# Two-layer hybrid: attention, recurrence, state-space scan, and routed experts

A Trainium2 kernel in raw Bass, and a series of changes to it. Each change is traced through the code, then its result is given.

The kernel runs two layers over 256 tokens: a mixer with rotary attention, a gated recurrence and a state-space branch, then routed experts processed in pairs. Each engine has its own instruction stream with its own `Fori(0, DEPTH)` loop; the sync queue streams weights into a ring and an arena, the tensor engine multiplies into PSUM, and the scalar and vector engines evacuate and transform. Ordering is by explicit semaphores: inside an engine, `after` counts `dve_step`, `act_step` or `pool_step` and waits for its own count, and between engines named semaphores carry each hand-over. Semaphores made by `lsem` are cleared by the gpsimd engine in each layer once `router_over` reaches 3, and it then raises `cleared` so that the next layer starts from zero. Before the layer loop the vector engine turns the positions into reduced angles, and inside the loop, in each layer, the scalar engine takes their `Sin` into the rotary tables `rsn` and `rc`.

## The inputs

The reference program's inputs, by name, type and shape:

~~~text
x: float32 [1, 256, 1024]
positions: int32 [1, 256]
mix_norm_g: float32 [2, 1024]
w_in: float32 [2, 1024, 6144]
conv_w: float32 [2, 4, 512]
conv_b: float32 [2, 512]
rg_wa: float32 [2, 8, 64, 64]
rg_ba: float32 [2, 512]
rg_wx: float32 [2, 8, 64, 64]
rg_bx: float32 [2, 512]
rg_lambda: float32 [2, 512]
lam_q1: float32 [2, 64]
lam_k1: float32 [2, 64]
lam_q2: float32 [2, 64]
lam_k2: float32 [2, 64]
subln_g: float32 [2, 128]
ssm_lambda_re: float32 [2, 32, 64]
ssm_lambda_im: float32 [2, 32, 64]
ssm_b_re: float32 [2, 32, 64, 16]
ssm_b_im: float32 [2, 32, 64, 16]
ssm_c_re: float32 [2, 32, 16, 64]
ssm_c_im: float32 [2, 32, 16, 64]
ssm_d: float32 [2, 32, 16]
ssm_log_dt: float32 [2, 32]
ssm_glu_w: float32 [2, 512, 512]
ssm_glu_b: float32 [2, 512]
proj_rnn: float32 [2, 512, 1024]
proj_attn: float32 [2, 512, 1024]
proj_ssm: float32 [2, 512, 1024]
w_out: float32 [2, 1024, 1024]
ffn_norm_g: float32 [2, 1024]
router_coarse_w: float32 [2, 1024, 4]
router_coarse_b: float32 [2, 4]
router_fine_w: float32 [2, 1024, 32]
router_fine_b: float32 [2, 32]
expert_w1: float32 [2, 4, 8, 1024, 512]
expert_w3: float32 [2, 4, 8, 1024, 512]
expert_w2: float32 [2, 4, 8, 512, 1024]
final_norm_g: float32 [1024]
~~~

## The kernel

This version passes the check below. Parts that the changes do not touch are left out, as marked.

~~~python
from contextlib import ExitStack
import concourse.bass as bass
from concourse import mybir
F32 = mybir.dt.float32
I32 = mybir.dt.int32
ALU = mybir.AluOpType
ACT = mybir.ActivationFunctionType
AX = mybir.AxisListType.X
ds = bass.ds
P = 128
DEPTH = 2
D = 1024
KD = D // P
SEQ = 256
TT = SEQ // P
W = 512
KW = W // P
GATE0 = 6 * W
HEADS = 4
HD = 64
HALF = HD // 2
JT = 16
NS = 64
GI = 16
NEXP = 32
PAIRS = NEXP // 2
SLOTS = 64
FF = 512
MAX_PASSES = SEQ // SLOTS
UNITS = 6
PAIR_UNITS = 12
UNIT = 2048
MIX_UNITS = 36
MIX_FILLS = MIX_UNITS // UNITS
C_ID, C_TRI, C_MASK, C_I64, C_I32, C_FREQ, C_LINIT, C_ONEM, C_I32M = 0, 128, 256, 384, 448, 480, 512, 514, 516
C_COLS = 548
R_DT, R_RE, R_IM, R_MIXG, R_FFNG, R_CW, R_CB, R_BA, R_BX, R_LAM, R_D, R_GLUB, R_SUB = (
    0, 16, 32, 48, 56, 64, 80, 84, 88, 92, 96, 100, 104)
R_ROWS = 105
LATE = 7
EARLY = 4 * (12 - LATE) - 15
PROJ_UNIT, GLU_UNIT, OUT_UNIT = (24, 28, 30), 26, 32
PARAM_ROWS = (
# ... lines 44 to 46 left out
N_ROWS = 1 + len(PARAM_ROWS)
N_PARAMS = 32
A_SMALL = 52, 136
BU_BANK = (4, 6, 4, 6, 4, 4, 4, 4)
MAGIC = 12582912.0
INV_2PI = 0.15915494309189535
PI = 3.141592502593994
PI_2A, PI_2B, PI_2C = 6.28125, 0.0019350051879882812, 3.0199159819567e-07
def mixer_units():
    units = []
    for c in (0, 5, 2, 3, 1, 4):
        units += [("in", c * W, kh) for kh in range(2)]
    for c in range(6):
        units += [("in", GATE0 + c * W, kh) for kh in range(2)]
    units += [("proj", 0, h) for h in range(2)]
    units += [("glu", 0, 0), ("glu", 1, 0)]
    units += [("proj", b, h) for b in (1, 2) for h in range(2)]
    units += [("out", h, kh) for h in range(2) for kh in range(2)]
    assert len(units) == MIX_UNITS
    return units
def hybrid_kernel(nc, a, consts, out):
    ctx = ExitStack()
    with ctx:
        def sb(name, shape, dt=F32):
            return ctx.enter_context(nc.sbuf_tensor(name, shape, dt))
        def sem(name):
            return ctx.enter_context(nc.semaphore(name))
        ring = sb("ring", [P, UNITS, UNIT])
        cst = sb("cst", [P, C_COLS])
        x = sb("x", [P, TT, D])
        xT = sb("xT", [P, KD, SEQ])
# ... lines 78 to 82 left out
        xrT = sb("xrT", [P, KW, SEQ + 3])
        grT = flat_arena[:, 9216:9216 + KW * SEQ].rearrange("p (k s) -> p k s", k=KW)
        uT = flat_arena[:, 10240:10240 + KW * SEQ].rearrange("p (k s) -> p k s", k=KW)
        zT = flat_arena[:, 11264:11264 + KW * SEQ].rearrange("p (k s) -> p k s", k=KW)
        qT = sb("qT", [P, HEADS, SEQ])
        kT = sb("kT", [P, HEADS, SEQ])
        work = sb("work", [P, 4, 4 * SEQ])
        tcos = sb("tcos", [P, 4, SEQ])
        tsin = sb("tsin", [P, 4, SEQ])
        bcos = sb("bcos", [P, JT, 32])
        bsin = sb("bsin", [P, JT, 32])
        attn_e = sb("attn_e", [P, 2, 2, SEQ])
        attn_w = sb("attn_w", [P, SEQ])
        attn_wT = sb("attn_wT", [P, 2, P])
        attn_o = sb("attn_o", [P, TT, W])
        raw = sb("raw", [P, P])
        ldt = sb("ldt", [16, 2])
        col = sb("col", [P, P])
        lamv = sb("lamv", [P, 4, HD])
        rbias = sb("rbias", [P, 36])
        rw = sb("rw", [P, KD, 36])
        wa = sb("wa", [P, KW, P])
        wx = sb("wx", [P, KW, P])
        bnat = sb("bnat", [P, 2, JT, 2 * GI])
        bmat = sb("bmat", [P, 2, KW, P])
        cdup = sb("cdup", [P, 2, KW, P])
        ccoef = sb("ccoef", [P, 3, JT, 2 * GI])
        s5 = sb("s5", [P, 24, JT])
        pre = sb("pre", [P, JT, 8, 2])
        rc = sb("rc", [P, TT, HALF])
        rsn = sb("rsn", [P, TT, HALF])
        angles = sb("angles", [P, 2, TT, HALF])
        notreset = sb("notreset", [P, SEQ])
        small = sb("small", [P, 160])
        lg = sb("lg", [P, TT, 36])
        ro = sb("ro", [P, 6, TT, NEXP])
        rank = sb("rank", [P, TT, NEXP + 2])
        gate = sb("gate", [P, TT, NEXP + 2])
        passes = sb("passes", [P, 1], I32)
        passes_f = sb("passes_f", [P, 1])
        ones = sb("ones", [P, P])
        pos_i = sb("pos_i", [P, TT], I32)
        isreset = sb("isreset", [P, SEQ])
        ps = ctx.enter_context(nc.psum_tensor("ps", [P, 8, 512], F32))
        final_g = flat_arena[:, 0:D]
        mT = stage[:, :, :].rearrange("p t (k s) -> p (t k) s", s=SEQ)
        rotor_tmp = zT[:, 2:4, :]
        rms_row = sb("rms_row", [P, SEQ])
        ident = cst[:, C_ID:C_ID + P]
        xe = work[:, 0, :].rearrange("p (k s) -> p k s", k=KD)
        ye = work[:, 1, :]
        hid = work[:, 2, 0:FF]
        sil = work[:, 2, FF:2 * FF]
        hT = work[:, 3, 0:FF].rearrange("p (f s) -> p f s", f=4)
        pgT = work[:, 3, FF:FF + SEQ]
        onehot = attn_o[:, :, 0:P]
        weighted = attn_o[:, :, P:2 * P]
        ring_ready = [sem(f"ring_ready{i}") for i in range(PAIR_UNITS)]
        unit_used = [sem(f"unit_used{i}") for i in range(PAIR_UNITS)]
        rows_ready, params_ready = sem("rows_ready"), sem("params_ready")
        arena_free = sem("arena_free")
        rotor_base, rotor_ready, rotor_used = sem("rotor_base"), sem("rotor_ready"), sem("rotor_used")
        pool_step = sem("pool_step")
        paced = sem("paced")
        pos_ready = sem("pos_ready")
        zeroed = sem("zeroed")
        out_ready = sem("out_ready")
        stored = sem("stored")
        layer_sems = []
        def lsem(name):
            s = sem(name)
            layer_sems.append(s)
            return s
        router_over, cleared = sem("router_over"), sem("cleared")
        x_loaded = sem("x_loaded")
        blocks_zeroed = sem("blocks_zeroed")
        dve_step, act_step = lsem("dve_step"), lsem("act_step")
        dve_moe_step, act_moe_step = sem("dve_moe_step"), sem("act_moe_step")
        param_cols, col_copied = lsem("param_cols"), lsem("col_copied")
        raw_dt = lsem("raw_dt")
        b_turned, b_copied = lsem("b_turned"), lsem("b_copied")
        c_turned, c_copied = lsem("c_turned"), lsem("c_copied")
        ss_ready, var_ready, root_ready = lsem("ss_ready"), lsem("var_ready"), lsem("root_ready")
        x_turned, xT_ready, xn_ready = lsem("x_turned"), lsem("xT_ready"), lsem("xn_ready")
        chunk_out = lsem("chunk_out")
        late_done, late_out = lsem("late_done"), lsem("late_out")
        diag_ready, row_done = lsem("diag_ready"), lsem("row_done")
        turned, turn_copied = lsem("turned"), lsem("turn_copied")
        fn_asked, fn_served = lsem("fn_asked"), lsem("fn_served")
        sp_ready = lsem("sp_ready")
        conv_ready, rgate_done, rgate_out = lsem("conv_ready"), lsem("rgate_done"), lsem("rgate_out")
        rg_root, yrnn_ready = lsem("rg_root"), lsem("yrnn_ready")
        rope_ready = lsem("rope_ready")
        score_done, w_ready = lsem("score_done"), lsem("w_ready")
        prob_in, prob_ready = lsem("prob_in"), lsem("prob_ready")
        wT_done, wT_out, o_done, o_out = lsem("wT_done"), lsem("wT_out"), lsem("o_done"), lsem("o_out")
        o_normed, oT_done, oT_out = lsem("o_normed"), lsem("oT_done"), lsem("oT_out")
        bu_done, bu_read = lsem("bu_done"), lsem("bu_read")
        s_ready, y_done, y_read = lsem("s_ready"), lsem("y_done"), lsem("y_read")
        z_in, z_out, glu_out, yssm_ready = lsem("z_in"), lsem("z_out"), lsem("glu_out"), lsem("yssm_ready")
        proj_read = lsem("proj_read")
        res_read = lsem("res_read")
        logit_done, sel_ready, cum_done = lsem("logit_done"), lsem("sel_ready"), lsem("cum_done")
        blank_pair = lsem("blank_pair")
        passes_pe, passes_act, passes_sp = sem("passes_pe"), sem("passes_act"), sem("passes_sp")
        silu_out, hid_ready = sem("silu_out"), sem("hid_ready")
        hT_done, hT_out = sem("hT_done"), sem("hT_out")
        pgT_done, pgT_out = sem("pgT_done"), sem("pgT_out")
        gather_done, xe_out, onehot_ready, weighted_ready = (
            sem("gather_done"), sem("xe_out"), sem("onehot_ready"), sem("weighted_ready"))
        ye_out = sem("ye_out")
        scat_done, scat_read = sem("scat_done"), sem("scat_read")
        rank_moved, layer_out, final_g_ready = sem("rank_moved"), sem("layer_out"), sem("final_g_ready")
        angle_ready, sine_ready = sem("angle_ready"), lsem("sine_ready")
        final_in, final_out = sem("final_in"), sem("final_out")
        units = mixer_units()
        def unit(u):
            v = ring[:, u, :] if u < UNITS else arena[:, u - UNITS, :]
            return v.rearrange("p (k n) -> p k n", n=W)
        def mixer_fill(i, l, p0):
            return l * MIX_FILLS + p0 * PAIRS + i // UNITS
        def pair_fill(u, l, g):
            return (l + 1) * MIX_FILLS + g if u < UNITS else g
        def used_in_mixer(eng, i, l, p0):
            eng.wait_ge(unit_used[i % UNITS], mixer_fill(i, l, p0) + 2)
        def used_in_pair(eng, u, l, g):
            eng.wait_ge(unit_used[u], pair_fill(u, l, g) + 2)
        def doubling(eng, tc, tsn, n, power, t0, t1, j0, nj):
            er = pre[:, j0:j0 + nj, power, 0].unsqueeze(2).to_broadcast([P, nj, n])
            ei = pre[:, j0:j0 + nj, power, 1].unsqueeze(2).to_broadcast([P, nj, n])
            c, s = tc[:, :, 0:n], tsn[:, :, 0:n]
            yield eng.tensor_tensor(t0, c, er, ALU.mult)
            yield eng.tensor_tensor(t1, s, ei, ALU.mult)
            yield eng.tensor_tensor(tc[:, :, n:2 * n], t0, t1, ALU.subtract)
            yield eng.tensor_tensor(t0, c, ei, ALU.mult)
            yield eng.tensor_tensor(t1, s, er, ALU.mult)
            yield eng.tensor_tensor(tsn[:, :, n:2 * n], t0, t1, ALU.add)
        rotors = ((tcos[:, :, :], tsin[:, :, :]), tuple(stage[:, t, :].rearrange("p (j s) -> p j s", s=SEQ) for t in range(2)))
        block = ctx.enter_context(nc.Block())
        @block.gpsimd
        def _(pool):
            for v in (bnat, cdup, wa, wx):
                ins = pool.memset(v[:], 0.0)
            ins.then_inc(blocks_zeroed, 1)
            with pool.Fori(0, DEPTH) as l:
                steps = [0]
                def after(ins):
                    steps[0] += 1
                    ins.then_inc(pool_step, 1)
                    pool.wait_ge(pool_step, steps[0])
                pool.wait_ge(rotor_base, l + 1)
                for k in range(1, 4):
# ... lines 235 to 246 left out
                    pool.sem_inc(rotor_ready, 1)
                pool.sem_clear(pool_step)
                pool.wait_ge(router_over, 3)
                pool.sem_clear(router_over)
                for s in layer_sems:
                    pool.sem_clear(s)
                pool.sem_inc(cleared, 1)
        @block.sync
        def _(sp):
# ... lines 256 to 262 left out
            def one(ap, l):
                v = ap[ds(l, 1)]
                names = " ".join("bcdef"[:len(v.shape) - 1])
                return v.rearrange(f"a {names} -> (a {names.split()[0]}) {' '.join(names.split()[1:])}")
            sp.dma_start(cst[:, :], consts).then_inc(x_loaded, 16)
            sp.dma_start(x[:, :, :], a["x"].rearrange("b (t p) d -> (b p) t d", p=P)).then_inc(x_loaded, 16)
            with nc.allow_non_contiguous_dma(reason="one position per partition"):
                sp.dma_start(pos_i[:, :], a["positions"].rearrange("b (t p) -> (b p) t", p=P)).then_inc(pos_ready, 16)
            sp.dma_start(notreset[:, :].bitcast(I32), a["positions"].to_broadcast([P, SEQ])).then_inc(pos_ready, 16)
            sp.wait_ge(zeroed, 1)
            with sp.Fori(0, DEPTH) as l:
                p0 = sp.value_load(passes[0:1, 0:1], min_val=0, max_val=MAX_PASSES * DEPTH)
                loads = [0]
                def load(dst, src):
                    loads[0] += 1
                    sp.dma_start(dst, src).then_inc(params_ready, 16)
                def rows(r, name, n):
                    v = a[name][ds(l, 1)]
                    names = "b c d"[:2 * len(v.shape) - 3]
                    sp.dma_start(raw[r:r + n, :], v.rearrange(f"a {names} -> (a {names})").rearrange("(n p) -> n p", p=P))\
                      .then_inc(rows_ready, 16)
                def fill(u, before, src, hold=False):
                    sp.wait_ge(unit_used[u], before + 1)
                    if hold:
                        sp.sem_inc(paced, 1)
                    src = src.rearrange("a p k n -> (a p) k n")
                    sp.dma_start(unit(u)[:, 0:src.shape[1], :], src).then_inc(ring_ready[u], 16)
# ... lines 290 to 347 left out
                sp.wait_ge(passes_sp, 1)
                sp.sem_clear(passes_sp)
                p1 = sp.value_load(passes[0:1, 0:1], min_val=0, max_val=MAX_PASSES * DEPTH)
                with sp.If(p0 + 1 < p1):
# ... lines 352 to 360 left out
        def _(pe):
# ... lines 362 to 365 left out
            with pe.Fori(0, DEPTH) as l:
# ... lines 367 to 369 left out
                def turn_x(k0, k1):
                    for k in range(k0, k1):
                        for t in range(TT):
                            mm = pe.transpose(ps[:, k // 2, (k % 2) * SEQ + t * P:(k % 2) * SEQ + (t + 1) * P],
                                              x[:, t, k * P:(k + 1) * P], ident)
                    return mm
                def spread_rms(n):
                    pe.wait_ge(diag_ready, n)
                    pe.wait_ge(xe_out, (l + 1) + p0 * PAIRS)
                    pe.matmul(ps[:, 4, 0:SEQ], ones[:, :], attn_w[:, :], start=True, stop=True).then_inc(row_done, 1)
# ... lines 380 to 395 left out
                def unit_ready(i):
                    pe.wait_ge(ring_ready[i % UNITS], (mixer_fill(i, l, p0) + 1) * 16)
                def in_part(c, kh, t):
# ... lines 399 to 403 left out
                    for k in range(4):
                        kk = 4 * kh + k
                        mm = pe.matmul(ps[:, 2 * (c % 2) + t, :], xT[:, kk, t * P:(t + 1) * P], unit(i % UNITS)[:, k, :],
                                       start=(kk == 0), stop=(kk == KD - 1))
                    if t == TT - 1:
                        mm.then_inc(unit_used[i % UNITS], 1)
                def in_half(c, kh):
                    for t in range(TT):
                        in_part(c, kh, t)
                def weights_first(bank, wt, m, k, yT, kk, last):
                    return pe.matmul(ps[:, bank + m // 2, (m % 2) * SEQ:(m % 2 + 1) * SEQ], wt[:, k, m * P:(m + 1) * P],
                                     yT[:, kk, :], start=(kk == 0), stop=(kk == last))
                def tile_T(c, m, bank):
                    for k in range(KD):
                        i = 2 * c + k // 4
                        mm = weights_first(bank, unit(i % UNITS), m, k % 4, xT, k, KD - 1)
                        if m == KW - 1 and k % 4 == 3:
                            mm.then_inc(unit_used[i % UNITS], 1)
                    return mm
                def in_half_T(c, h):
                    if h == 0:
                        if c >= 2:
                            pe.wait_ge(chunk_out, c - 1)
                        unit_ready(2 * c)
                        unit_ready(2 * c + 1)
                    for m in (2 * h, 2 * h + 1):
                        tile_T(c, m, 2 * (c % 2))
# ... lines 431 to 476 left out
                def turn_w(n):
                    h, t = divmod(n, TT)
                    if n == 0:
                        pe.wait_ge(chunk_out, LATE)
                    pe.wait_ge(w_ready, n + 1)
                    for k in range(t + 1):
                        mm = pe.transpose(ps[:, 2, k * P:(k + 1) * P], attn_w[:, k * P:(k + 1) * P], ident)
                    mm.then_inc(wT_done, 1)
# ... lines 485 to 511 left out
                def cy(k):
                    pe.wait_ge(s_ready, k + 1)
                    for q in range(4):
                        j = 4 * k + q
                        for n, (cm, w) in enumerate(((0, 0), (1, 1), (2, 2), (2, 3))):
                            mm = pe.matmul(ps[32 * q:32 * q + 32, 4, 0:SEQ], ccoef[:, cm, j, :],
                                           work[:, w, q * SEQ:(q + 1) * SEQ], start=(n == 0), stop=(n == 3))
                    mm.then_inc(y_done, 1)
# ... lines 520 to 601 left out
                def out_half(h, kh):
                    i = OUT_UNIT + 2 * h + kh
                    pe.wait_ge(proj_read, 5 + kh)
                    unit_ready(i)
                    wt = unit(i % UNITS)
                    for t in range(TT):
                        for k in range(4):
                            kk = 4 * kh + k
                            mm = pe.matmul(ps[:, 2 * h + t, :], xT[:, kk, t * P:(t + 1) * P], wt[:, k, :],
                                           start=(kk == 0), stop=(kk == KD - 1))
                    mm.then_inc(unit_used[i % UNITS], 1)
                def logits(h):
                    pe.wait_ge(xT_ready, 2 + h)
                    for t in range(TT):
                        for k in range(4 * h, 4 * h + 4):
                            mm = pe.matmul(ps[:, 6 + t, 0:36], xT[:, k, t * P:(t + 1) * P], rw[:, k, :],
                                           start=(k == 0), stop=(k == KD - 1))
                    return mm
# ... lines 620 to 630 left out
                sel = ro[:, 0, :, :]
                tri = cst[:, C_TRI:C_TRI + P]
                pe.matmul(ps[:, 7, 0:32], tri, sel[:, 0, :], start=True, stop=True)
                pe.matmul(ps[:, 7, 32:64], ones[:, :], sel[:, 0, :], start=True, stop=False)
# ... lines 635 to 637 left out
                def gather(ready):
                    pe.wait_ge(onehot_ready, ready)
                    pe.wait_ge(xe_out, ready)
                    for k in range(KD):
                        for t in range(TT):
                            mm = pe.matmul(ps[:, 4 + k // 4, (k % 4) * P:(k % 4 + 1) * P], stage[:, t, k * P:(k + 1) * P],
                                           onehot[:, t, :], start=(t == 0), stop=(t == TT - 1))
                    mm.then_inc(gather_done, 1)
                def scatter(g):
                    for n in range(2 * TT):
                        h, t = divmod(n, TT)
                        pe.wait_ge(scat_read, g * (2 * TT) + n + 1)
                        pe.matmul(ps[:, 7 - n % 2, :], pgT[:, t * P:(t + 1) * P], ye[:, h * W:(h + 1) * W],
                                  start=True, stop=True).then_inc(scat_done, 1)
# ... lines 652 to 654 left out
                pe.wait_ge(passes_pe, 1)
                pe.sem_clear(passes_pe)
                pe.nop().then_inc(router_over, 1)
                p1 = pe.value_load(passes[0:1, 0:1], min_val=0, max_val=MAX_PASSES * DEPTH)
                with pe.Fori(p0, p1) as p:
                    with pe.Fori(0, PAIRS) as i:
# ... lines 661 to 663 left out
                        for n in range(2):
                            for kh in range(2):
                                for e in range(2):
                                    pe.wait_ge(ring_ready[u + e], (pair_fill(u + e, l, g) + 1) * 16)
                                for k in range(4):
                                    kk = 4 * kh + k
                                    for e in range(2):
                                        wt = unit(u + e)
                                        mm = pe.matmul(ps[64 * e:64 * e + 64, n, :], xe[:, kk, 64 * e:64 * e + 64], wt[:, k, :],
                                                       start=(kk == 0), stop=(kk == KD - 1))
                                        if k == 3:
                                            mm.then_inc(unit_used[u + e], 1)
# ... lines 676 to 680 left out
                        pe.wait_ge(scat_read, (g + l + 1) * (2 * TT) + 2)
                        for f in range(4):
                            mm = pe.transpose(ps[:, 6, f * P:(f + 1) * P], hid[:, f * P:(f + 1) * P], ident)
                        mm.then_inc(hT_done, 1)
                        pe.wait_ge(weighted_ready, g + (l + 1))
                        for t in range(TT):
                            mm = pe.transpose(ps[:, 7, t * P:(t + 1) * P], weighted[:, t, :], ident)
                        mm.then_inc(pgT_done, 1)
                        gather(g + (l + 2))
                        pe.wait_ge(hT_out, g + 1)
                        for h in range(2):
                            for e in range(2):
                                pe.wait_ge(ring_ready[u + e], (pair_fill(u + e, l, g) + 1) * 16)
                            for k in range(4):
                                for e in range(2):
                                    wt = unit(u + e)
                                    mm = pe.matmul(ps[64 * e:64 * e + 64, 2 + h, :], hT[:, k, 64 * e:64 * e + 64], wt[:, k, :],
                                                   start=(k == 0), stop=(k == 3))
                                    if k == 3:
                                        mm.then_inc(unit_used[u + e], 1)
                            u += 2
                pe.wait_ge(ye_out, p1 * PAIRS + 1)
                pe.wait_ge(pgT_out, p1 * PAIRS + 1)
                scatter(p1 * PAIRS + l)
        @block.scalar
        def _(act):
            act.wait_ge(x_loaded, 32)
            act.wait_ge(zeroed, 1)
            act.nop().then_inc(xe_out, 1)
            act.nop().then_inc(ye_out, 1)
            act.nop().then_inc(pgT_out, 1)
            with act.Fori(0, DEPTH) as l:
                p0 = act.value_load(passes[0:1, 0:1], min_val=0, max_val=MAX_PASSES * DEPTH)
                act.wait_ge(cleared, l + 1)
                act.wait_ge(layer_out, l + 1)
                steps = [0]
                def after(ins):
                    steps[0] += 1
                    ins.then_inc(act_step, 1)
                    act.wait_ge(act_step, steps[0])
                def squares(c0, c1, s):
                    for t in range(TT):
                        after(act.activation(work[:, 3, c0:c1], x[:, t, c0:c1], ACT.Square, accum_out=small[:, s + t:s + t + 1]))
                def root(n, v, m):
                    act.wait_ge(var_ready, m)
                    act.activation(v, v, ACT.Sqrt).then_inc(root_ready, 1)
                squares(0, D, 0)
                act.nop().then_inc(ss_ready, 1)
                root(0, small[:, 2:4], 1)
                act.wait_ge(param_cols, 1)
                after(act.activation(col[:, 0:R_ROWS], ps[:, 6, 0:R_ROWS], ACT.Copy))
                act.nop().then_inc(col_copied, 1)
                act.nop().then_inc(col_copied, 1)
                def serve(m, v, f):
                    act.wait_ge(fn_asked, m + 1)
                    act.activation(v, v, f).then_inc(fn_served, 1)
                serve(0, small[:, 20:40], ACT.Tanh)
                serve(1, s5[:, 0, :], ACT.Tanh)
                serve(2, s5[:, 3:5, :], ACT.Sin)
                act.wait_ge(angle_ready, 1)
                act.activation(rsn[:, :, :], angles[:, 0, :, :], ACT.Sin).then_inc(sine_ready, 1)
                act.activation(rc[:, :, :], angles[:, 1, :, :], ACT.Sin).then_inc(sine_ready, 1)
                def chunk(c):
                    used_in_mixer(act, 2 * c + 1, l, p0)
                    src, f = ps[:, 2 * (c % 2):2 * (c % 2) + 2, :], ACT.Copy
                    if c in (2, 3, 5):
                        n = (2, 3, 5).index(c)
                        dst = qkv[:, :, n * W:(n + 1) * W]
                    else:
                        src = src.rearrange("p b (k s) -> p (b k) s", s=SEQ)
                        if c == 4:
                            dst, f = grT[:, :, :], ACT.Gelu_apprx_tanh
                        elif c < 2:
                            dst = (xrT[:, :, 3:], uT[:, :, :])[c]
                        else:
                            dst, f = gatesT[:, (c - 6) * KW:(c - 5) * KW, :], ACT.Sigmoid
                    act.activation(dst, src, f).then_inc(chunk_out, 1)
                def turn_copy(n, dst):
                    act.wait_ge(turned, n + 1)
                    act.activation(dst, ps[:, 6:8, :].rearrange("p b (k s) -> p (b k) s", s=SEQ), ACT.Copy)\
                       .then_inc(turn_copied, 1)
                chunk(0)
                act.wait_ge(b_turned, 1)
                for n in range(2):
                    after(act.activation(bmat[:, n, :, :].rearrange("p k c -> p (k c)"), ps[:, 4 + n, :], ACT.Copy))
                act.nop().then_inc(b_copied, 1)
                act.wait_ge(c_turned, 1)
                after(act.activation(work[:, 0, :], ps[:, 6:8, :].rearrange("p b n -> p (b n)"), ACT.Copy))
                act.nop().then_inc(c_copied, 1)
                act.nop().then_inc(c_copied, 1)
                chunk(1)
                for n in range(2):
                    act.wait_ge(rgate_done, n + 1)
# ... lines 774 to 851 left out
                act.wait_ge(passes_act, 1)
                act.sem_clear(passes_act)
                act.nop().then_inc(router_over, 1)
                p1 = act.value_load(passes[0:1, 0:1], min_val=0, max_val=MAX_PASSES * DEPTH)
                def gathered(n):
                    act.wait_ge(gather_done, n)
                    for k in range(KD):
                        ins = act.activation(xe[:, k, :], ps[:, 4 + k // 4, (k % 4) * P:(k % 4 + 1) * P], ACT.Copy,
                                             scale=col[:, R_FFNG + k:R_FFNG + k + 1])
                    ins.then_inc(xe_out, 1)
# ... lines 862 to 881 left out
        def _(dve):
            steps = [0]
            def after(ins):
                steps[0] += 1
                ins.then_inc(dve_step, 1)
                dve.wait_ge(dve_step, steps[0])
            def tt(o, i0, i1, op):
                after(dve.tensor_tensor(o, i0, i1, op))
            def tsc(o, i0, s1, s2, op0, op1=None):
                after(dve.tensor_scalar(o, i0, s1, s2, op0, op1) if op1 is not None
                      else dve.tensor_scalar(o, i0, s1, None, op0))
            def stt(o, i0, s, i1, op0, op1):
                after(dve.scalar_tensor_tensor(o, i0, s, i1, op0, op1))
            MUL, ADD, SUB, MAX, MIN, EQ = ALU.mult, ALU.add, ALU.subtract, ALU.max, ALU.min, ALU.is_equal
            def reduce_angle(th, kk, c):
                tsc(kk, th, INV_2PI, MAGIC, MUL, ADD)
                tsc(kk, kk, MAGIC, None, SUB)
                for part in (PI_2A, PI_2B, PI_2C):
                    stt(th, kk, -part, th, MUL, ADD)
                tsc(th, th, -PI, PI, MAX, MIN)
                stt(c, th, -1.0, th, MUL, MAX)
                tsc(c, c, -1.0, PI / 2, MUL, ADD)
            after(dve.memset(xrT[:, :, 0:3], 0.0))
            after(dve.memset(ones[:, :], 1.0))
            after(dve.memset(passes_f[:, :], 0.0))
            after(dve.tensor_copy(passes[:, :], passes_f[:, :]))
            dve.nop().then_inc(zeroed, 1)
            dve.nop().then_inc(scat_read, 1)
            dve.nop().then_inc(scat_read, 1)
            dve.nop().then_inc(cleared, 1)
            dve.nop().then_inc(layer_out, 1)
            dve.wait_ge(x_loaded, 32)
            dve.wait_ge(pos_ready, 32)
            after(dve.tensor_copy(isreset[:, :], notreset[:, :].bitcast(I32)))
            tsc(isreset[:, :], isreset[:, :], 0.0, None, EQ)
            tsc(notreset[:, :], isreset[:, :], -1.0, None, ADD)
            after(dve.tensor_copy(small[:, 8:8 + TT], pos_i[:, :]))
            for t in range(TT):
                tsc(angles[:, 0, t, :], cst[:, C_FREQ:C_FREQ + HALF], small[:, 8 + t:9 + t], None, MUL)
            kk = attn_w[:, 0:TT * HALF].rearrange("p (t e) -> p t e", t=TT)
            reduce_angle(angles[:, 0, :, :], kk, angles[:, 1, :, :])
            dve.nop().then_inc(angle_ready, 1)
            dve.sem_clear(dve_step)
            with dve.Fori(0, DEPTH) as l:
                p0 = dve.value_load(passes[0:1, 0:1], min_val=0, max_val=MAX_PASSES * DEPTH)
                dve.wait_ge(cleared, l + 1)
                steps[0] = 0
                dve.wait_ge(rows_ready, (l + 1) * (16 * N_ROWS))
                after(dve.tensor_copy(raw[0:16, :].rearrange("j (h n) -> j h n", h=2),
                                      ldt[:, :].unsqueeze(2).to_broadcast([16, 2, NS])))
                dve.nop().then_inc(raw_dt, 1)
                def normed(n, m, g0):
                    dve.wait_ge(ss_ready, n)
                    tsc(small[:, 2:4], small[:, 0:2], 1.0 / D, 1e-6, MUL, ADD)
                    dve.nop().then_inc(var_ready, 1)
                    dve.wait_ge(root_ready, m)
                    after(dve.reciprocal(small[:, 4:6], small[:, 2:4]))
                    for t in range(TT):
                        tsc(attn_w[:, t * P:(t + 1) * P], ident, small[:, 4 + t:5 + t], None, MUL)
                    dve.nop().then_inc(diag_ready, 1)
                    dve.wait_ge(row_done, n)
                    after(dve.tensor_copy(rms_row[:, :], ps[:, 4, 0:SEQ]))
                    dve.wait_ge(x_turned, n)
                    dve.wait_ge(col_copied, 1)
                    for k in range(KD):
                        stt(xT[:, k, :], ps[:, k // 2, (k % 2) * SEQ:(k % 2 + 1) * SEQ], col[:, g0 + k:g0 + k + 1],
                            rms_row[:, :], MUL, MUL)
                    dve.nop().then_inc(xT_ready, 1)
                normed(1, 1, R_MIXG)
                e = small[:, 20:40]
                tsc(small[:, 20:36], col[:, R_DT:R_DT + JT], 1 / 32, None, MUL)
                tsc(small[:, 40:44], col[:, R_LAM:R_LAM + KW], -1.0, None, MUL)
                tt(small[:, 36:40], small[:, 40:44], col[:, R_LAM:R_LAM + KW], MIN)
                tsc(small[:, 36:40], small[:, 36:40], 1 / 32, None, MUL)
# ... lines 956 to 969 left out
                tt(SN, li, dt, MUL)
                reduce_angle(SN, T0, CS)
                dve.nop().then_inc(fn_asked, 1)
                y4, z4, zz, po = small[:, 36:40], small[:, 120:124], small[:, 124:128], small[:, 128:132]
# ... lines 974 to 984 left out
                dve.nop().then_inc(sp_ready, 1)
                tt(small[:, 84:85], col[:, R_SUB:R_SUB + 1], cst[:, ds(l + C_ONEM, 1)], MUL)
                dve.wait_ge(fn_served, 2)
                tsc(T0, Q, 1.0, None, ADD)
# ... lines 989 to 1040 left out
                def double(tc, tsn, n, power, t0, t1, j0, nj):
                    for ins in doubling(dve, tc, tsn, n, power, t0, t1, j0, nj):
                        after(ins)
# ... lines 1044 to 1049 left out
                def tables(k, tmp):
                    tc, tsn = rotors[k % 2]
                    after(dve.tensor_copy(tc[:, :, 0:32], bcos[:, 4 * k:4 * k + 4, :]))
                    after(dve.tensor_copy(tsn[:, :, 0:32], bsin[:, 4 * k:4 * k + 4, :]))
                    for n in (5, 6, 7):
                        t0, t1 = (tmp[:, r * 512:r * 512 + (4 << n)].rearrange("p (j n) -> p j n", j=4) for r in range(2))
                        double(tc, tsn, 1 << n, n, t0, t1, 4 * k, 4)
# ... lines 1057 to 1068 left out
                def scans(k, n):
                    for q in range(4):
                        r = slice(q * SEQ, (q + 1) * SEQ)
                        m = MAG[:, 4 * k + q:4 * k + q + 1].to_broadcast([P, SEQ])
                        after(dve.tensor_tensor_scan(work[:, n + 1, r], m, work[:, n, r], 0.0, MUL, ADD))
                def recur_re(k):
                    tt(work[:, 0, :], work[:, 0, :], work[:, 1, :], ADD)
                    tt(work[:, 2, :], work[:, 2, :], work[:, 3, :], SUB)
                    scans(k, 0)
# ... lines 1078 to 1087 left out
                def y_out(k):
                    dve.wait_ge(y_done, k + 1)
                    stt(zT[:, k, :], uT[:, k, :], col[:, R_D + k:R_D + k + 1], ps[:, 4, 0:SEQ], MUL, ADD)
                    dve.nop().then_inc(y_read, 1)
# ... lines 1092 to 1095 left out
                def kws(v):
                    return v.rearrange("p (k s) -> p k s", k=KW)
# ... lines 1098 to 1104 left out
                tt(kws(work[:, 3, :]), kws(work[:, 3, :]), nrb, MUL)
                tt(kws(work[:, 3, :]), kws(work[:, 3, :]), rsb, ADD)
                tt(work[:, 2, :], work[:, 2, :], work[:, 0, :], MUL)
                tt(work[:, 3, :], work[:, 3, :], work[:, 2, :], MUL)
                for k in range(KW):
                    r = slice(k * SEQ, (k + 1) * SEQ)
                    after(dve.tensor_tensor_scan(xrT[:, k, 3:], work[:, 1, r], work[:, 3, r], 0.0, MUL, ADD))
                mask = cst[:, C_MASK:C_MASK + P]
                def masked(n):
                    t = n % TT
                    dve.wait_ge(score_done, n + 1)
                    sc, e, r = ps[:, 6:8, 0:SEQ], attn_e[:, n % 2], A_SMALL[n % 2]
                    if t == 1:
                        after(dve.tensor_copy(e[:, :, 0:P], sc[:, :, 0:P]))
                    tt(e[:, :, t * P:(t + 1) * P], sc[:, :, t * P:(t + 1) * P],
                       mask.unsqueeze(1).to_broadcast([P, 2, P]), ADD)
                    after(dve.tensor_reduce(small[:, r:r + 2], e[:, :, 0:(t + 1) * P], AX, MAX))
                    tsc(small[:, r:r + 2], small[:, r:r + 2], -HD ** -0.5, None, MUL)
                    dve.nop().then_inc(prob_in, 1)
                def weights(n):
                    t = n % TT
                    e, r = attn_e[:, n % 2], A_SMALL[n % 2]
                    dve.wait_ge(prob_ready, n + 1)
                    after(dve.reciprocal(small[:, r + 4:r + 6], small[:, r + 2:r + 4]))
                    tt(small[:, r + 5:r + 6], small[:, r + 5:r + 6], small[:, 88:89], MUL)
                    if n >= 1:
                        dve.wait_ge(wT_done, n)
                    w = attn_w[:, 0:(t + 1) * P]
                    tsc(w, e[:, 0, 0:(t + 1) * P], small[:, r + 4:r + 5], None, MUL)
                    stt(w, e[:, 1, 0:(t + 1) * P], small[:, r + 5:r + 6], w, MUL, ADD)
                    dve.nop().then_inc(w_ready, 1)
                dve.wait_ge(sine_ready, 2)
                dve.wait_ge(chunk_out, 4)
                flat = work[:, 0, :], work[:, 1, :]
                for t in range(TT):
                    xx = qkv[:, t, 0:2 * W].rearrange("p (h c e) -> p h c e", c=2, e=HALF)
                    t0, t1 = (w.rearrange("p (h c e) -> p h c e", c=2, e=HALF) for w in flat)
                    cb, sbc = (v[:, t, :].unsqueeze(1).unsqueeze(1).to_broadcast([P, 4 * HEADS, 2, HALF]) for v in (rc, rsn))
                    tt(t0, xx, cb, MUL)
                    tt(t1, xx, sbc, MUL)
                    tt(xx[:, :, 0, :], t0[:, :, 0, :], t1[:, :, 1, :], SUB)
                    tt(xx[:, :, 1, :], t0[:, :, 1, :], t1[:, :, 0, :], ADD)
                dve.nop().then_inc(rope_ready, 1)
                turn_in(0)
                turn_in(1)
                recur_re(0)
                recur_im(0)
                dve.wait_ge(chunk_out, 5)
                tt(grT[:, :, :], grT[:, :, :], xrT[:, :, 3:], MUL)
                dve.nop().then_inc(yrnn_ready, 1)
                y_out(0)
                dve.wait_ge(rotor_ready, l * 3 + 1)
                turn_in(2)
                turn_in(3)
                recur_re(1)
                recur_im(1)
                dve.wait_ge(fn_served, 4)
                tt(small[:, 88:89], small[:, 87:88], small[:, 86:87], SUB)
                tt(small[:, 88:89], small[:, 88:89], cst[:, ds(l + C_LINIT, 1)], SUB)
                s5_steps = (
                    lambda: y_out(1), lambda: (dve.wait_ge(rotor_ready, l * 3 + 2), turn_in(4)), lambda: (turn_in(5), recur_re(2)),
                    lambda: recur_im(2),
                    lambda: (dve.wait_ge(rotor_ready, l * 3 + 3), y_out(2)), lambda: turn_in(6), lambda: (turn_in(7), recur_re(3)), lambda: recur_im(3))
# ... lines 1168 to 1224 left out
                def first_of_max(oh, v, n):
                    io, io_less = (cst[:, c:c + n].unsqueeze(1).to_broadcast([P, TT, n]) for c in (C_I32, C_I32M))
                    after(dve.tensor_reduce(m2, v, AX, MAX))
                    tt(oh, v, m2.unsqueeze(2).to_broadcast([P, TT, n]), EQ)
                    stt(oh, oh, -64.0, io, MUL, ADD)
                    after(dve.tensor_reduce(m3, oh, AX, MIN))
                    tt(oh, io_less, m3.unsqueeze(2).to_broadcast([P, TT, n]), EQ)
# ... lines 1232 to 1259 left out
                tsc(rank[:, :, NEXP:], rank[:, :, 0:2], -float(SLOTS), None, ADD)
                io64 = cst[:, C_I64:C_I64 + SLOTS]
                def one_hots(e0):
                    for e in range(2):
                        for t in range(TT):
                            ins = dve.tensor_scalar(onehot[:, t, e * SLOTS:(e + 1) * SLOTS], io64,
                                                    rank[:, t, ds(e0 + e, 1)], None, EQ)
                    return ins
                def weigh(e0):
                    for e in range(2):
                        for t in range(TT):
                            ins = dve.tensor_scalar(weighted[:, t, e * SLOTS:(e + 1) * SLOTS], io64,
                                                    rank[:, t, ds(e0 + e, 1)], gate[:, t, ds(e0 + e, 1)], EQ, MUL)
                    return ins
# ... lines 1274 to 1342 left out
def constants():
# ... lines 1344 to 1352 left out
    c[:, C_I32M:C_I32M + NEXP] = np.arange(NEXP) - 64
    c[:, C_FREQ:C_FREQ + HALF] = np.float32(10000.0) ** (-np.arange(0, HD, 2, dtype=np.float32) / np.float32(HD))
    for n in range(DEPTH):
        init = 0.8 - 0.6 * math.exp(-0.3 * n)
# ... lines 1357 to 1359 left out
def kernel(**inputs):
# ... lines 1361 to 1366 left out
    for name, v in inputs.items():
# ... lines 1368 to 1371 left out
        aps[name] = nc.dram_tensor("in_" + name, v.shape, _mybir.dt.from_np(v.dtype), kind="ExternalInput").ap()
    arrays["consts"] = constants()
    consts = nc.dram_tensor("consts", (P, C_COLS), F32, kind="ExternalInput").ap()
    out = nc.dram_tensor("result", (1, SEQ, D), F32, kind="ExternalOutput").ap()
# ... lines 1376 to 1378 left out
~~~

## The check

Each version is built for the chip and then run in the instruction-level simulator with its race detector on. The run must end, and the outputs must be finite and agree with the reference within bounds. A version can fail by a data race (a PSUM bank conflict among them), a semaphore race, a deadlock, NaN or inf, wrong values, a read of memory that it has not written, or a refusal by the build. The simulator fills memory that was never written with NaN and refuses most reads of bytes that still belong to an earlier tile.

## Change 1, to the kernel above

~~~diff
--- before.py
+++ after.py
@@ -111,7 +111,6 @@
         pre = sb("pre", [P, JT, 8, 2])
         rc = sb("rc", [P, TT, HALF])
         rsn = sb("rsn", [P, TT, HALF])
-        angles = sb("angles", [P, 2, TT, HALF])
         notreset = sb("notreset", [P, SEQ])
         small = sb("small", [P, 160])
         lg = sb("lg", [P, TT, 36])
@@ -193,7 +192,7 @@
         ye_out = sem("ye_out")
         scat_done, scat_read = sem("scat_done"), sem("scat_read")
         rank_moved, layer_out, final_g_ready = sem("rank_moved"), sem("layer_out"), sem("final_g_ready")
-        angle_ready, sine_ready = sem("angle_ready"), lsem("sine_ready")
+        angle_ready, sine_ready = sem("angle_ready"), sem("sine_ready")
         final_in, final_out = sem("final_in"), sem("final_out")
         units = mixer_units()
         def unit(u):
@@ -709,6 +708,9 @@
             act.nop().then_inc(xe_out, 1)
             act.nop().then_inc(ye_out, 1)
             act.nop().then_inc(pgT_out, 1)
+            act.wait_ge(angle_ready, 1)
+            act.activation(rsn[:, :, :], rsn[:, :, :], ACT.Sin).then_inc(sine_ready, 1)
+            act.activation(rc[:, :, :], rc[:, :, :], ACT.Sin).then_inc(sine_ready, 1)
             with act.Fori(0, DEPTH) as l:
                 p0 = act.value_load(passes[0:1, 0:1], min_val=0, max_val=MAX_PASSES * DEPTH)
                 act.wait_ge(cleared, l + 1)
@@ -737,9 +739,6 @@
                 serve(0, small[:, 20:40], ACT.Tanh)
                 serve(1, s5[:, 0, :], ACT.Tanh)
                 serve(2, s5[:, 3:5, :], ACT.Sin)
-                act.wait_ge(angle_ready, 1)
-                act.activation(rsn[:, :, :], angles[:, 0, :, :], ACT.Sin).then_inc(sine_ready, 1)
-                act.activation(rc[:, :, :], angles[:, 1, :, :], ACT.Sin).then_inc(sine_ready, 1)
                 def chunk(c):
                     used_in_mixer(act, 2 * c + 1, l, p0)
                     src, f = ps[:, 2 * (c % 2):2 * (c % 2) + 2, :], ACT.Copy
@@ -915,13 +914,13 @@
             after(dve.tensor_copy(isreset[:, :], notreset[:, :].bitcast(I32)))
             tsc(isreset[:, :], isreset[:, :], 0.0, None, EQ)
             tsc(notreset[:, :], isreset[:, :], -1.0, None, ADD)
-            after(dve.tensor_copy(small[:, 8:8 + TT], pos_i[:, :]))
+            after(dve.tensor_copy(small[:, 0:TT], pos_i[:, :]))
             for t in range(TT):
-                tsc(angles[:, 0, t, :], cst[:, C_FREQ:C_FREQ + HALF], small[:, 8 + t:9 + t], None, MUL)
+                tsc(rsn[:, t, :], cst[:, C_FREQ:C_FREQ + HALF], small[:, t:t + 1], None, MUL)
             kk = attn_w[:, 0:TT * HALF].rearrange("p (t e) -> p t e", t=TT)
-            reduce_angle(angles[:, 0, :, :], kk, angles[:, 1, :, :])
+            reduce_angle(rsn[:, :, :], kk, rc[:, :, :])
             dve.nop().then_inc(angle_ready, 1)
-            dve.sem_clear(dve_step)
+            dve.wait_ge(sine_ready, 2)
             with dve.Fori(0, DEPTH) as l:
                 p0 = dve.value_load(passes[0:1, 0:1], min_val=0, max_val=MAX_PASSES * DEPTH)
                 dve.wait_ge(cleared, l + 1)
@@ -1133,7 +1132,6 @@
                     tsc(w, e[:, 0, 0:(t + 1) * P], small[:, r + 4:r + 5], None, MUL)
                     stt(w, e[:, 1, 0:(t + 1) * P], small[:, r + 5:r + 6], w, MUL, ADD)
                     dve.nop().then_inc(w_ready, 1)
-                dve.wait_ge(sine_ready, 2)
                 dve.wait_ge(chunk_out, 4)
                 flat = work[:, 0, :], work[:, 1, :]
                 for t in range(TT):
~~~

The change drops `angles`, computes both `Sin` tables once in place in `rsn` and `rc` before the layer loop, moves the positions to `small[:, 0:TT]`, makes `sine_ready` a plain semaphore, and replaces `dve.sem_clear(dve_step)` with a wait on `sine_ready`. Two things are to be checked: whether `squares` writes `small` only after the position reads, and whether `dve_step` is zero when the loop resets `steps[0]`.

`squares(0, D, 0)` sends its `accum_out` to `small[:, 0:1]` and `small[:, 1:2]`, where the positions now lie. On the scalar queue it follows `act.wait_ge(angle_ready, 1)`. The vector engine raises `angle_ready` after 18 `after` calls, each waited for, and the two products are calls 9 and 10. The position reads come first.

Those 18 calls (four set-up writes, three for the reset rows, one position copy, two products, eight in `reduce_angle`) leave `dve_step` at 18. `dve.wait_ge(sine_ready, 2)` subtracts nothing, yet the loop sets `steps[0] = 0`. In layer 0 the waits for 1 to 18 are already met.

In `normed`, call 2 writes `small[:, 2:4]`, and the nop raising `var_ready` no longer waits for it. The Trainium skill's PSUM page says such an increment needs only dispatch, so `root(0, small[:, 2:4], 1)` is released on columns not yet written. Call 3 writes `small[:, 4:6]`, and the next operation takes them as its scalar with the same void wait. The `root` read of `small[:, 2:4]` can meet unwritten memory.

Verdict: it reads memory that it has not written, or goes out of bounds.

Result: the version read memory that it had not written, or went out of bounds.

~~~text
RuntimeError: Attempt to read data for sbuf tensor small (id: 41) accessed memory that's uninitialized
~~~

## Change 2, to the kernel above

~~~diff
--- before.py
+++ after.py
@@ -915,13 +915,13 @@
             after(dve.tensor_copy(isreset[:, :], notreset[:, :].bitcast(I32)))
             tsc(isreset[:, :], isreset[:, :], 0.0, None, EQ)
             tsc(notreset[:, :], isreset[:, :], -1.0, None, ADD)
-            after(dve.tensor_copy(small[:, 8:8 + TT], pos_i[:, :]))
+            after(dve.tensor_copy(small[:, 0:TT], pos_i[:, :]))
             for t in range(TT):
-                tsc(angles[:, 0, t, :], cst[:, C_FREQ:C_FREQ + HALF], small[:, 8 + t:9 + t], None, MUL)
+                tsc(rsn[:, t, :], cst[:, C_FREQ:C_FREQ + HALF], small[:, t:t + 1], None, MUL)
             kk = attn_w[:, 0:TT * HALF].rearrange("p (t e) -> p t e", t=TT)
-            reduce_angle(angles[:, 0, :, :], kk, angles[:, 1, :, :])
+            reduce_angle(rsn[:, :, :], kk, rc[:, :, :])
             dve.nop().then_inc(angle_ready, 1)
-            dve.sem_clear(dve_step)
+            dve.wait_ge(sine_ready, 2)
             with dve.Fori(0, DEPTH) as l:
                 p0 = dve.value_load(passes[0:1, 0:1], min_val=0, max_val=MAX_PASSES * DEPTH)
                 dve.wait_ge(cleared, l + 1)
~~~

The change has the vector engine build the angles in `rsn` and `rc` from positions in `small[:, 0:TT]`, and puts a wait on `sine_ready` where `dve_step` was cleared. Two things are to be checked: whether the scalar engine can reach its `sine_ready` increments without anything the vector engine does after that wait, and whether `squares` writes `small` only after the position reads.

The `sine_ready` increments stand inside the scalar loop, behind `root(0, small[:, 2:4], 1)`, which waits for `var_ready` at 1. That count comes from `normed` in the vector loop, and the vector engine enters its loop only after `dve.wait_ge(sine_ready, 2)`. Each queue needs the other, so a circle lies ahead. Behind it the in-loop `Sin` still takes `angles`, which the angle steps no longer fill.

`squares(0, D, 0)` runs earlier, before `root`. Its waits are `x_loaded` at 32, `zeroed` at 1, `cleared` at 1 and `layer_out` at 1. The vector engine raises the last three right after its four set-up writes, ahead of the position copy. The copy into `small[:, 0:TT]` waits for `x_loaded`, `pos_ready` and `dve_step` at 7, none of which `Square` raises.

The first `Square` writes `small[:, 0:1]` and the copy writes `small[:, 0:2]`, with no semaphore ordering the pair. A sum can land on the positions, or the positions on a sum. Both writes precede the two waits that close the circle, so the data race is met first.

Verdict: it fails with a data race.

Result: the version failed with a data race.

~~~text
RaceCondition: Single-core race (core 0)
WRITE(small) without proper synchronization with prior op WRITE(small) which is Activation instruction #1, but this WRITE is only synchronized with Activation instructions through #0.
Prior Instruction I-1990 : ACT Activation wait:S[layer_out]>=R[Activation_tmp_1986] out=[dt.float32@work_set+3072:[[4096, 128], [1, 1024]], dt.float32@small_set:[[160, 128], [1, 1]]] in=[dt.float32@x_set:[[2048, 128], [1, 1024]], 0, 1, 0] func=ActivationFunctionType.Square  update:S[act_step]++1
Current Instruction I-2337 : DVE TensorCopy wait:S[dve_step]>=7 out=[dt.float32@small_set:[[160, 128], [1, 2]]] in=[dt.int32@pos_i_set:[[2, 128], [1, 2]]]  update:S[dve_step]++1
~~~

## Change 3, to the kernel above

~~~diff
--- before.py
+++ after.py
@@ -111,7 +111,6 @@
         pre = sb("pre", [P, JT, 8, 2])
         rc = sb("rc", [P, TT, HALF])
         rsn = sb("rsn", [P, TT, HALF])
-        angles = sb("angles", [P, 2, TT, HALF])
         notreset = sb("notreset", [P, SEQ])
         small = sb("small", [P, 160])
         lg = sb("lg", [P, TT, 36])
@@ -193,7 +192,7 @@
         ye_out = sem("ye_out")
         scat_done, scat_read = sem("scat_done"), sem("scat_read")
         rank_moved, layer_out, final_g_ready = sem("rank_moved"), sem("layer_out"), sem("final_g_ready")
-        angle_ready, sine_ready = sem("angle_ready"), lsem("sine_ready")
+        angle_ready, sine_ready = sem("angle_ready"), sem("sine_ready")
         final_in, final_out = sem("final_in"), sem("final_out")
         units = mixer_units()
         def unit(u):
@@ -709,6 +708,9 @@
             act.nop().then_inc(xe_out, 1)
             act.nop().then_inc(ye_out, 1)
             act.nop().then_inc(pgT_out, 1)
+            act.wait_ge(angle_ready, 1)
+            act.activation(rsn[:, :, :], rsn[:, :, :], ACT.Sin).then_inc(sine_ready, 1)
+            act.activation(rc[:, :, :], rc[:, :, :], ACT.Sin).then_inc(sine_ready, 1)
             with act.Fori(0, DEPTH) as l:
                 p0 = act.value_load(passes[0:1, 0:1], min_val=0, max_val=MAX_PASSES * DEPTH)
                 act.wait_ge(cleared, l + 1)
@@ -737,9 +739,6 @@
                 serve(0, small[:, 20:40], ACT.Tanh)
                 serve(1, s5[:, 0, :], ACT.Tanh)
                 serve(2, s5[:, 3:5, :], ACT.Sin)
-                act.wait_ge(angle_ready, 1)
-                act.activation(rsn[:, :, :], angles[:, 0, :, :], ACT.Sin).then_inc(sine_ready, 1)
-                act.activation(rc[:, :, :], angles[:, 1, :, :], ACT.Sin).then_inc(sine_ready, 1)
                 def chunk(c):
                     used_in_mixer(act, 2 * c + 1, l, p0)
                     src, f = ps[:, 2 * (c % 2):2 * (c % 2) + 2, :], ACT.Copy
@@ -917,9 +916,9 @@
             tsc(notreset[:, :], isreset[:, :], -1.0, None, ADD)
             after(dve.tensor_copy(small[:, 8:8 + TT], pos_i[:, :]))
             for t in range(TT):
-                tsc(angles[:, 0, t, :], cst[:, C_FREQ:C_FREQ + HALF], small[:, 8 + t:9 + t], None, MUL)
+                tsc(rsn[:, t, :], cst[:, C_FREQ:C_FREQ + HALF], small[:, 8 + t:9 + t], None, MUL)
             kk = attn_w[:, 0:TT * HALF].rearrange("p (t e) -> p t e", t=TT)
-            reduce_angle(angles[:, 0, :, :], kk, angles[:, 1, :, :])
+            reduce_angle(rsn[:, :, :], kk, rc[:, :, :])
             dve.nop().then_inc(angle_ready, 1)
             dve.sem_clear(dve_step)
             with dve.Fori(0, DEPTH) as l:
@@ -1133,7 +1132,6 @@
                     tsc(w, e[:, 0, 0:(t + 1) * P], small[:, r + 4:r + 5], None, MUL)
                     stt(w, e[:, 1, 0:(t + 1) * P], small[:, r + 5:r + 6], w, MUL, ADD)
                     dve.nop().then_inc(w_ready, 1)
-                dve.wait_ge(sine_ready, 2)
                 dve.wait_ge(chunk_out, 4)
                 flat = work[:, 0, :], work[:, 1, :]
                 for t in range(TT):
~~~

The change drops `angles`, computes both `Sin` tables once in place in `rsn` and `rc` before the layer loop, makes `sine_ready` a plain semaphore, and removes the vector engine's wait on it. Two things are to be checked: whether the wait on `chunk_out` orders the rotary reads of `rc` and `rsn` after both activations, and whether both tables stay unmodified through every layer.

The scalar program now issues both `Sin` lines before its loop, and `chunk` inside it. The vector engine makes its rotary reads behind `dve.wait_ge(chunk_out, 4)`, and `chunk_out` rises by 1 when a `chunk` activation completes. The Trainium skill's PSUM page calls the ScalarE queue strict FIFO, with engine-attached increments firing on completion. Four completed chunks therefore lie behind both `Sin` instructions, and the removed wait carried no further order. The `Sin` lines start after `angle_ready`, which follows 18 waited vector steps ending in `reduce_angle`. Those steps need only `x_loaded` at 32 and `pos_ready` at 32, from two initial DMAs each, so the new wait closes no circle.

In the rotary code `rc` and `rsn` appear as `cb` and `sbc`, sources of `tt(t0, xx, cb, MUL)` and `tt(t1, xx, sbc, MUL)`; the destinations are `work` and `qkv`. The in-loop activations that rewrote the tables are removed. Table values depend on the positions and `C_FREQ`, with no `l` in them, so layer 1 needs what layer 0 read. `dve.sem_clear(dve_step)` remains, so step counts restart from zero.

Verdict: it passes the check.

Result: the version passed the check.

## Change 4, to the kernel above

~~~diff
--- before.py
+++ after.py
@@ -193,7 +193,7 @@
         ye_out = sem("ye_out")
         scat_done, scat_read = sem("scat_done"), sem("scat_read")
         rank_moved, layer_out, final_g_ready = sem("rank_moved"), sem("layer_out"), sem("final_g_ready")
-        angle_ready, sine_ready = sem("angle_ready"), lsem("sine_ready")
+        angle_ready, sine_ready = sem("angle_ready"), sem("sine_ready")
         final_in, final_out = sem("final_in"), sem("final_out")
         units = mixer_units()
         def unit(u):
~~~

The change creates `sine_ready` with `sem` instead of `lsem`, so it leaves `layer_sems` and is no longer cleared in each layer. Two things are to be checked: whether the second layer's reads of `rc` and `rsn` are ordered after that layer's `Sin` activations when `sine_ready` keeps its count, and whether those activations start only after the first layer's reads finish.

`sine_ready` rises by 2 in each layer, so it stands at 2 when layer 1 begins and `dve.wait_ge(sine_ready, 2)` passes there at once. The next line is `dve.wait_ge(chunk_out, 4)`. `chunk_out` is still an `lsem`: the gpsimd engine clears it before raising `cleared`, and the vector loop head waits for `cleared` at `l + 1`. Its four increments in layer 1 come from `chunk` activations, which the scalar program places after the two `Sin` lines. The Trainium skill's PSUM page gives ScalarE a strict FIFO queue, so four finished chunks put both tables before the rotary reads.

In layer 0 every rotary `tt` goes through `after`, and the vector engine waits for each on `dve_step`. Layer 1's `Sin` lines stand behind `root(0, small[:, 2:4], 1)`, which needs `var_ready` at 1. That semaphore is cleared before layer 1, and the scalar engine waits for `cleared` at 2 first, so the count is the vector engine's layer-1 `normed`. That code follows the finished layer-0 reads, and the overwrite therefore comes after them.

Verdict: it passes the check.

Result: the version passed the check.

## Change 5, on top of change 3

~~~diff
--- before.py
+++ after.py
@@ -914,9 +914,9 @@
             after(dve.tensor_copy(isreset[:, :], notreset[:, :].bitcast(I32)))
             tsc(isreset[:, :], isreset[:, :], 0.0, None, EQ)
             tsc(notreset[:, :], isreset[:, :], -1.0, None, ADD)
-            after(dve.tensor_copy(small[:, 8:8 + TT], pos_i[:, :]))
+            after(dve.tensor_copy(small[:, 0:TT], pos_i[:, :]))
             for t in range(TT):
-                tsc(rsn[:, t, :], cst[:, C_FREQ:C_FREQ + HALF], small[:, 8 + t:9 + t], None, MUL)
+                tsc(rsn[:, t, :], cst[:, C_FREQ:C_FREQ + HALF], small[:, t:t + 1], None, MUL)
             kk = attn_w[:, 0:TT * HALF].rearrange("p (t e) -> p t e", t=TT)
             reduce_angle(rsn[:, :, :], kk, rc[:, :, :])
             dve.nop().then_inc(angle_ready, 1)
~~~

The change moves the converted positions from `small[:, 8:8 + TT]` to `small[:, 0:TT]`, which the angle products then read as their per-partition scalars. Two things are to be checked: whether the first `squares` call writes its `accum_out` columns of `small` only after those products have read the positions, and whether `accum_out` replaces the positions left there instead of adding to them.

The position copy is vector step 8 and the two products that read `small[:, t:t + 1]` are steps 9 and 10. Each `after` waits for its own count, `reduce_angle` takes the count to 18, and only then is `angle_ready` raised. On the scalar queue `act.wait_ge(angle_ready, 1)` and the two `Sin` lines stand before the loop, and `squares(0, D, 0)` stands inside it. The sums for `small[:, 0:1]` and `small[:, 1:2]` therefore start after the positions have been written and read.

`accum_out` names an output of the activation. The Trainium skill's page on ScalarE activation tables says that the fp32 results are added along the free dimension into the engine's own accumulator. In the kernel above the positions lie in columns 8 and 9, and layer 0's first `Square` writes column 0 while it is unfilled; adding to the destination there would read memory that was never written, yet that kernel passes. The sum therefore replaces the positions, and `tsc(small[:, 2:4], small[:, 0:2], 1.0 / D, 1e-6, MUL, ADD)`, which waits for `ss_ready`, reads pure sums of squares.

Verdict: it passes the check.

Result: the version passed the check.
